# A change to a kernel

A Trainium2 kernel in Tile. Each change is traced through the code before it is run; then its result is given, and at the end why.

## The inputs

From the reference program:

~~~python
D_MODEL = 1024
BATCH = 1
SEQ = 1024
DEPTH = 1
GRID_W = 64
HEAD_DIM = 64
D_MIX = D_MODEL
C_WIDTH = D_MIX // 4
A_WIDTH = ((D_MIX - C_WIDTH) // 2 // HEAD_DIM) * HEAD_DIM
B_WIDTH = D_MIX - C_WIDTH - A_WIDTH
A_HEADS = A_WIDTH // HEAD_DIM
B_HEADS = B_WIDTH // HEAD_DIM
NA_KH = 8
NA_KW = 16
POOL_WINDOWS = (2, 4, 8, 16)
N_POOL_GROUPS = 4
POOL_CH = C_WIDTH // N_POOL_GROUPS
R_W = 32
R_A = 32
R_G = 64
DECAY_SCALE = math.exp(-0.5)
GN_EPS = 64e-5
IN_WIDTH = 3 * A_WIDTH + 3 * B_WIDTH + R_W + R_A + R_G + C_WIDTH
N_GROUPS = 4
EXPERTS_PER_GROUP = 8
N_EXPERTS = N_GROUPS * EXPERTS_PER_GROUP
TOP_K = 2
D_EXPERT = 512
MOE_BLOCK = 128
ALPHA = (2 * DEPTH) ** 0.25
BETA = (8 * DEPTH) ** -0.25
LN_EPS = 1e-5
NEG_INF = -1e30
kernel_name = "hybrid_natten_rwkv7_pool_hmoe_encoder"
~~~

The reference program's inputs, by name, type and shape:

~~~text
x: float32 [1, 1024, 1024]
c: float32 [1, 1024]
w_mod: float32 [1, 1024, 6144]
b_mod: float32 [1, 6144]
w_in: float32 [1, 1024, 2688]
na_rpb: float32 [1, 6, 15, 31]
rw_conv: float32 [1, 3, 1152]
rw_w0: float32 [1, 2, 384]
rw_w_up: float32 [1, 2, 32, 384]
rw_a0: float32 [1, 2, 384]
rw_a_up: float32 [1, 2, 32, 384]
rw_g_up: float32 [1, 64, 384]
rw_k_k: float32 [1, 384]
rw_k_a: float32 [1, 384]
rw_r_k: float32 [1, 6, 64]
rw_gn_gain: float32 [1, 384]
rw_gn_bias: float32 [1, 384]
pool_w: float32 [1, 4, 64, 64]
pool_scale: float32 [1, 256]
w_out: float32 [1, 1024, 1024]
ln1_gain: float32 [1, 1024]
ln1_bias: float32 [1, 1024]
ln2_gain: float32 [1, 1024]
ln2_bias: float32 [1, 1024]
moe_w_group: float32 [1, 1024, 4]
moe_b_group: float32 [1, 4]
moe_w_expert: float32 [1, 1024, 32]
moe_b_expert: float32 [1, 32]
moe_w_gate: float32 [1, 32, 1024, 512]
moe_w_up: float32 [1, 32, 1024, 512]
moe_w_down: float32 [1, 32, 512, 1024]
~~~

## The kernel

This version passes the check below. Parts that the changes do not touch are left out, as marked.

~~~python
import itertools
import math
from contextlib import ExitStack, nullcontext
import numpy as np
import concourse.bass as bass
import concourse.tile as tile
from concourse import mybir
F32 = mybir.dt.float32
F32R = mybir.dt.float32r
I32 = mybir.dt.int32
AF = mybir.ActivationFunctionType
OP = mybir.AluOpType
AX = mybir.AxisListType
PSUM = bass.MemoryType.PSUM
DRAM = bass.MemoryType.DRAM
D = 1024
S = 1024
NH = 384
# ... lines 19 to 21 left out
ALPHA = 2.0 ** 0.25
LN_EPS = 1e-5
GN_EPS = 64e-5
NB, NPRE, NX, NY, NP = 3, 3, 4, 3, 50
NEG = -1e30
_CONST_COLS = {}
def _consts():
    blocks = []
    pos = 0
    def add(name, a):
        nonlocal pos
        a = np.asarray(a, np.float32)
        assert a.shape[0] == 128
        _CONST_COLS[name] = (pos, a.shape[1])
        blocks.append(a)
        pos += a.shape[1]
# ... lines 38 to 68 left out
    cs = np.clip(q - 8, 0, 48)
    add("colmask", np.where((kc >= cs) & (kc < cs + 16), 0.0, NEG))
    t = np.arange(S)
    ed = np.zeros((128, 2, 16), np.float32)
    iv = np.zeros((128, 2), np.float32)
    for g, win in enumerate((2, 4, 8, 16)):
        lo = np.clip(t - win // 2, 0, S - 1)
        hi = np.clip(t + win // 2 - 1, 0, S - 1)
        rc = (1.0 / (hi - lo + 1)).astype(np.float32)
        rows = slice(64 * (g % 2), 64 * (g % 2) + 64)
        ed[rows, g // 2, :8] = rc[:8]
        ed[rows, g // 2, 8:] = rc[-8:]
        iv[rows, g // 2] = 1.0 / win
    add("pedge", ed.reshape(128, 32))
    add("pinv", iv)
    add("iota128", np.broadcast_to(np.arange(128), (128, 128)))
# ... lines 85 to 91 stand in the diff
    add("m3", np.broadcast_to((128 * np.arange(8)[:, None] + np.array([0, 32, 64])).reshape(1, 24), (128, 24)))
    add("before", np.broadcast_to(2 * np.arange(1, 16) + (3 - NPRE), (128, 15)))
    return np.ascontiguousarray(np.concatenate(blocks, axis=1))
XTB, WAT, WMB, UB, WB = 2, (3, 5, 7), 3, 2, 3
NPE, UACT, AHEAD = 2, 1, 2
_CONSTS = _consts()
_NCOL = _CONSTS.shape[1]
# ... lines 99 to 105 stand in the diff
F0, FS, SOLVE, INV, OUT = 17, ((1,), (1,), (1, 0)), 2, 13, 1
W0 = 3
class Builder:
    def __init__(self, nc, I, out):
        self.nc, self.I, self.out = nc, I, out
    def setup(self):
        nc, tc, I = self.nc, self.tc, self.I
        self.cp = self.ctx.enter_context(tc.tile_pool(name="cp", bufs=1))
        self.dram = self.ctx.enter_context(tc.tile_pool(name="dram", bufs=1, space=DRAM))
        cst = self.cst
        nc.sync.dma_start(cst[:, 0:256], I["consts"][:, 0:256])
        self.C = {k: cst[:, a:a + n] for k, (a, n) in _CONST_COLS.items()}
        self.C["iota32"] = self.C["iota128"][:, 0:32]
        eps = self.cp.tile([128, 4], F32, name="eps")
        nc.vector.memset(eps[:, 0:1], LN_EPS)
        nc.vector.memset(eps[:, 1:2], GN_EPS)
        nc.vector.memset(eps[:, 2:3], 0.0)
        self.eps = eps
    def columns(self):
        nc, I = self.nc, self.I
# ... lines 126 to 144 left out
        self.fc = self.cp.tile([128, 2, 3, 16], F32, name="fc")
    def split(self, pool, src, shape, tag, bufs, eng=None):
# ... lines 147 to 170 left out
    def mod_acc(self, pool, c0, n, acc, bufs, eng=None):
        nc, I = self.nc, self.I
# ... lines 173 to 180 left out
    def phase1(self):
        nc, tc, I, C = self.nc, self.tc, self.I, self.C
        ident = C["ident"]
        dt = lambda n, *s: self.dram.tile(list(s), F32, name=n)
        hd = self.hd = dt("hd", 18, 128, S)
        self.wd = dt("wd", 2, 3, 128, 2, 1040)
        self.zrd, self.bkd = dt("zrd", 3, 2, 128, 2048), dt("bkd", 3, 2, 128, 2048)
        self.vtd, self.bgd = dt("vtd", 3, 64, 16, 128), dt("bgd", 3, 128, 2, S)
        pool = lambda n, bufs=1, **k: tc.tile_pool(name=n, bufs=bufs, reuse_waits="tile", **k)
        with ExitStack() as ctx:
# ... lines 191 to 197 left out
            with pool("xs", 2, side="right") as xs:
# ... lines 199 to 204 left out
                bc = xs.tile([128, 2, 8], F32, name="bc", bufs=1)
# ... lines 206 to 227 left out
                pgs = [[ps.tile([128, 512], F32, name="pg", bufs=4) for _ in range(2)] for _ in range(2)]
                pgs.append([ps.tile([128, 512], F32, name="pt", bufs=3) for _ in range(2)])
                m1 = xs.tile([128, 2, 8], F32, name="m1", bufs=1)
                after = got.ins
                def modulate(k):
                    wm = xs.tile([128, 2, 8, 128], F32, name="wm", bufs=WMB)
                    acc = xs.tile([128, 2, 128], F32, name="acc")
# ... lines 235 to 251 left out
                    for i in range(2):
                        x, sh, sc = xnT[i][:, k, :], m1[:, 0, k:k + 1], m1[:, 1, k:k + 1]
# ... lines 254 to 283 left out
            def gemm(c0, evac):
                wh, wl = self.load_w(wp, c0)
                for nh in range(2):
                    pg = ps.tile([128, 512], F32, name="pg", bufs=4)
# ... lines 288 to 290 left out
            def heads(first, hp, part=(1, 0, 2)):
                for i in part:
                    h = st.tile([128, S], F32, name="h")
                    gemm(NH * (first + i) + 128 * hp,
                         lambda nh, ns, pg: nc.scalar.activation(h[:, ns], pg, AF.Copy,
                                                                 scale=0.125 if first + i == 0 else 1.0))
                    nc.sync.dma_start(hd[3 * (first + i) + hp], h)
            with pool("lb", side="right") as lb:
# ... lines 299 to 301 left out
                def done(n, evac, also=None):
# ... lines 303 to 329 left out
    def layer_norm(self, pool, src, dst, act=False):
# ... lines 331 to 343 left out
    def norm_rows(self, pool, src, sums, junk, dst, gain, bias, alone, out_sum):
        nc, n = self.nc, -1.0 / D
        mv = pool.tile([128, 4], F32, name="mv", bufs=6)
        if sums.shape[1] == 2:
            nc.vector.tensor_scalar(mv[:, 0:1], sums[:, 0:1], sums[:, 1:2], n, op0=OP.add, op1=OP.mult)
        else:
            nc.vector.tensor_scalar(mv[:, 0:1], sums, n, None, op0=OP.mult)
        nc.scalar.activation(junk, src, AF.Square, bias=mv[:, 0:1], accum_out=mv[:, 1:2])
        nc.scalar.activation(mv[:, 2:3], mv[:, 1:2], AF.Sqrt, bias=self.eps[:, 0:1], scale=1.0 / D)
        nc.vector.reciprocal(mv[:, 3:4], mv[:, 2:3])
        if alone:
            for h in range(2):
                c = slice(512 * h, 512 * h + 512)
                nc.vector.scalar_tensor_tensor(dst[:, c], src[:, c], mv[:, 0:1], gain[:, c], op0=OP.add, op1=OP.mult)
                nc.vector.scalar_tensor_tensor(dst[:, c], dst[:, c], mv[:, 3:4], bias[:, c], op0=OP.mult, op1=OP.add,
                                               accum_out=out_sum[:, h:h + 1] if out_sum is not None else None)
            return
        nc.vector.tensor_mul(mv[:, 1:2], mv[:, 0:1], mv[:, 3:4])
        nc.scalar.activation(dst, src, AF.Identity, bias=mv[:, 1:2], scale=mv[:, 3:4])
        nc.gpsimd.tensor_mul(dst, dst, gain)
        if out_sum is None:
            nc.vector.tensor_add(dst, dst, bias)
        else:
            nc.vector.scalar_tensor_tensor(dst, dst, 1.0, bias, op0=OP.mult, op1=OP.add, accum_out=out_sum)
    def mod_rest(self, mr, ps):
        nc, C = self.nc, self.C
        for i in range(4):
            for q in range(4):
                c0 = 2048 + 1024 * i + 256 * q
                acc = mr.tile([128, 256], F32, name="acc2")
# ... lines 374 to 383 left out
        nc, C = self.nc, self.C
# ... lines 385 to 409 left out
        for nh in range(2):
# ... lines 411 to 418 left out
        nc, I = self.nc, self.I
# ... lines 420 to 429 left out
        R = slice
# ... lines 431 to 434 left out
    def low_rank(self, lb, nh, pg):
        nc, ns, al = self.nc, slice(512 * nh, 512 * nh + 512), slice(32, 64)
# ... lines 437 to 445 left out
        nc.scalar.activation(t, pg, AF.Tanh, scale=0.5)
# ... lines 447 to 451 left out
    def lora(self, ps, lb):
        nc, C = self.nc, self.C
        for d in range(2):
            sig = lb.tile([128, 8, NH], F32, name="sig")
            for tt in range(8):
                pg = ps.tile([128, NH], F32, name="pg", bufs=4)
# ... lines 458 to 481 left out
    def natten_bias(self):
        nc, tc, I = self.nc, self.tc, self.I
        self.rpbd = self.dram.tile([90, 64, 128], F32, name="rpbd")
        with tc.tile_pool(name="rp", bufs=1) as rp:
# ... lines 486 to 490 left out
    def natten(self, hp, at, ps):
        nc, tc, C = self.nc, self.tc, self.C
        bank = self.bank
        bias = at.tile([128, 15, 64], F32, name="bias")
# ... lines 495 to 508 left out
                nc.tensor.transpose(pt[:, 128 * j:128 * j + 128], vT[:, 128 * c:128 * c + 128], C["ident"])
# ... lines 510 to 546 left out
                        nc.tensor.transpose(pt[:, 128 * j:128 * j + 128], p[:, 128 * (g + j):128 * (g + j) + 128], C["ident"])
# ... lines 548 to 569 left out
        nc, C = self.nc, self.C
# ... lines 571 to 584 left out
        nc.scalar.activation(sq, k, AF.Square, scale=self.kk_c[:, hp:hp + 1])
# ... lines 586 to 597 left out
        for nh in range(2):
# ... lines 599 to 612 left out
                nc.tensor.transpose(pv[:, 128 * j:128 * j + 128], v[:, 128 * tt:128 * tt + 128], C["ident"])
# ... lines 614 to 646 left out
        for nh in range(2):
# ... lines 648 to 661 left out
        nc, C = self.nc, self.C
# ... lines 663 to 684 left out
    def rwkv_solve(self, am, rp, first=False):
        nc, C = self.nc, self.C
# ... lines 687 to 701 left out
        T = rp.tile([128, 32, 32], F32, name="T")
# ... lines 703 to 717 left out
    def rwkv_inverse(self, am, t, rp, tp, ps):
        nc, C = self.nc, self.C
# ... lines 720 to 722 left out
        tt = tp.tile([128, 16, 2, 64], F32, name="tt", bufs=2)
# ... lines 724 to 737 left out
        for g in range(4):
            lo, y1 = self.lo, self.y1
# ... lines 740 to 743 left out
            py = ps.tile([128, 4, 64], F32, name="g")
# ... lines 745 to 758 left out
    def rwkv_scan(self, hp, am, tt, rp, ps, after, yp=None):
        nc, C = self.nc, self.C
# ... lines 761 to 777 left out
                    nc.tensor.transpose(pk[:, j], bk[:, j], C["ident"])
# ... lines 779 to 782 left out
        def direction(d):
# ... lines 784 to 814 left out
            for step in range(16):
# ... lines 816 to 819 left out
                fc = self.fc[:, d, hp, 4 * g + j:4 * g + j + 1]
# ... lines 821 to 869 left out
    def rwkv_out(self, hp, y, rp, ps, to=None):
        nc, C = self.nc, self.C
# ... lines 872 to 887 left out
        for nh in range(2):
            ns = slice(512 * nh, 512 * nh + 512)
# ... lines 890 to 895 left out
                self.gate = nc.tensor.transpose(pt[:, j], y[:, 4 * nh + j], C["ident"]).ins
# ... lines 897 to 904 left out
    def phase3_weights(self, p3, wp, mk):
        nc, I = self.nc, self.I
# ... lines 907 to 912 left out
        self.rows = p3.tile([128, 3, D], F32, name="rows")
# ... lines 914 to 922 left out
    def phase3(self, p3, wo, mk, ps):
        nc, tc, I, C = self.nc, self.tc, self.I, self.C
        rows = self.rows
        with ExitStack() as ctx:
            def first(x, **k):
                p = ctx.enter_context(tc.tile_pool(name=f"w{x}", bufs=1, reuse_waits="tile", **k))
# ... lines 929 to 933 left out
            wk = ctx.enter_context(tc.tile_pool(name="wk", bufs=2, reuse_waits="tile"))
# ... lines 935 to 937 left out
            def load(tt):
                ts = slice(128 * tt, 128 * tt + 128)
# ... lines 940 to 949 left out
            def project(tt):
# ... lines 951 to 961 left out
                sm = wk.tile([128, 4], F32, name="sm", bufs=4)
                for nh in range(2):
                    ns = slice(512 * nh, 512 * nh + 512)
                    pg = ps.tile([128, 512], F32, name="pg")
# ... lines 966 to 970 left out
                    nc.vector.scalar_tensor_tensor(t[:, ns], t[:, ns], ALPHA, pg, op0=OP.mult, op1=OP.add,
                                                   accum_out=sm[:, nh:nh + 1])
# ... lines 973 to 976 left out
            def norms(tt, x1, sm, cum):
                ts = slice(128 * tt, 128 * tt + 128)
# ... lines 979 to 989 left out
                        nc.tensor.transpose(pt[:, j], u[:, 128 * k:128 * k + 128], C["ident"])
                    nc.scalar.copy(uT[kh], pt)
                pl = ps.tile([128, 36], F32, name="pg" if tt >= PLG else "pl")
# ... lines 993 to 995 left out
            done = []
# ... lines 997 to 1006 left out
    def expert_parts(self, x, w, parts):
        for i in parts:
            src = self.I[("moe_w_gate", "moe_w_up", "moe_w_down")[i]][0, x]
            yield w[i], src.rearrange("(p k) n -> p k n", k=8) if i < 2 else src.rearrange("(j p) n -> p j n", p=128)
    def expert_load(self, x, w, parts):
        for dst, src in self.expert_parts(x, w, parts):
            self.nc.sync.dma_start(dst, src)
    def route_tile(self, tt, pl, cum, wk, ps):
        nc, C = self.nc, self.C
        V = nc.vector
        ix, pos, mx, ge = (self.rs[n] for n in ("ix", "pos", "mx", "ge"))
# ... lines 1018 to 1020 left out
        def first_max(src, n, m, i):
# ... lines 1022 to 1024 left out
            V.tensor_tensor_reduce(out=c, in0=c, in1=iota[:, 0:n], scale=1.0, scalar=1e30, op0=OP.add, op1=OP.min,
                                   accum_out=i)
# ... lines 1027 to 1030 left out
        pen = tile(4, "pen")
# ... lines 1032 to 1058 left out
        for j in range(2):
            c = tile(32, "c32")
            V.tensor_tensor_reduce(out=c, in0=pc[:, 0:32], in1=oh[j], scale=1.0, scalar=0.0, op0=OP.mult, op1=OP.add,
                                   accum_out=pos[:, j, tt:tt + 1])
# ... lines 1063 to 1070 left out
    def router(self, tc):
        nc, I = self.nc, self.I
        self.rtc = tc
        with ExitStack() as ctx:
            p = ctx.enter_context(tc.tile_pool(name="rt", bufs=1))
            ps = ctx.enter_context(tc.tile_pool(name="psr", bufs=2, space=PSUM))
            self.expert_load(2, (self.wg[2], self.wu[2], self.wd[2]), range(3))
            self.route(p, ps)
    def route(self, p, ps):
        nc, C = self.nc, self.C
        n = [0]
        def T(*shape, dt=F32):
            n[0] += 1
            return p.tile([128, *shape], dt, name=f"rt{n[0]}")
        V = nc.vector
        S1 = V.tensor_single_scalar
        bc = lambda a, m: a[:, :, None].to_broadcast([128, a.shape[1], m])
# ... lines 1088 to 1093 stand in the diff
        nbi = T(33, dt=I32)
        V.tensor_copy(nbi, cnt)
        S1(nbi, nbi, 127, op=OP.add)
        S1(nbi, nbi, 7, op=OP.arith_shift_right)
        nA, nV, hot, nB, key = T(33), T(33), T(33), T(33), T(33)
        V.tensor_copy(nA, nbi)
        V.tensor_scalar(hot, cnt, 128.0, None, op0=OP.is_gt)
        V.scalar_tensor_tensor(nA, C["kbase"], 0.0, nA, op0=OP.is_ge, op1=OP.add)
        V.scalar_tensor_tensor(nA, nA, 1.0, hot, op0=OP.subtract, op1=OP.mult)
        V.tensor_sub(nV, nA, hot)
        V.scalar_tensor_tensor(key, cnt, -32.0, C["kbase"], op0=OP.mult, op1=OP.add)
        V.scalar_tensor_tensor(nB, cnt, 0.0, hot, op0=OP.is_gt, op1=OP.subtract)
        V.scalar_tensor_tensor(nB, C["kbase"], NPRE - 0.5, nB, op0=OP.is_gt, op1=OP.mult)
        tot = T(2)
# ... lines 1108 to 1114 left out
        V.tensor_reduce(col(3), w[E], axis=AX.X, op=OP.add)
        V.tensor_scalar(col(5), col(3), 2.0, float(3 - NPRE) + 4096.0, op0=OP.mult, op1=OP.add)
        V.scalar_tensor_tensor(col(5), hot[E, 32:33], -4096.0, col(5), op0=OP.mult, op1=OP.add)
        oh = T(32)
        V.tensor_scalar(oh[E], C["ident"][E, 0:32], col(5), None, op0=OP.mult)
        pz = ps.tile([128, 512], F32, name="pg", bufs=4)
        nc.tensor.matmul(pz[0:32, 96:128], C["ones"][E, 0:32], oh[E], start=True, stop=True)
        di, dj = T(16, dt=I32), T(16, dt=I32)
        row, un = T(16), T(16)
        V.tensor_copy(di, fl(self.rs["pos"]))
        S1(dj, di, 127, op=OP.bitwise_and)
        V.tensor_copy(row, dj)
        ohr, ohs = T(16, 128), T(16, 128, dt=F32R)
        for j in range(16):
            last = nc.gpsimd.tensor_scalar(ohr[:, j], C["iota128"], row[:, j:j + 1], None, op0=OP.is_equal)
            nc.scalar.activation(ohs[:, j], ohr[:, j], AF.Copy, scale=C["orow1"][:, j:j + 1])
        S1(di, di, 7, op=OP.arith_shift_right)
        V.tensor_copy(un, di)
# ... lines 1133 to 1140 stand in the diff
        V.tensor_reduce(col(1), w[E], axis=AX.X, op=OP.add)
        V.tensor_scalar(w[E, 0:15], C["before"][E], col(1), None, op0=OP.is_le)
        V.tensor_reduce(col(2), w[E, 0:15], axis=AX.X, op=OP.add)
        V.scalar_tensor_tensor(col(2), col(2), tot[E, 0:1], col(1), op0=OP.min, op1=OP.add)
        V.tensor_scalar(w[E], pz[E, 96:128], col(1), None, op0=OP.is_le)
        V.tensor_reduce(col(1), w[E], axis=AX.X, op=OP.add)
        V.scalar_tensor_tensor(col(2), col(1), float(NPRE), col(2), op0=OP.add, op1=OP.add)
        V.scalar_tensor_tensor(col(2), col(2), ec(3), ec(2), op0=OP.mult, op1=OP.add)
        V.scalar_tensor_tensor(q[E, 6:7], col(0), 1.0, ec(4), op0=OP.add, op1=OP.subtract)
        V.scalar_tensor_tensor(q[E, 7:8], col(3), 1.0, ec(4), op0=OP.add, op1=OP.subtract)
# ... lines 1151 to 1153 left out
        V.scalar_tensor_tensor(col(4), col(7), 64.0, col(6), op0=OP.mult, op1=OP.add)
        oh = T(32)
        V.tensor_scalar(oh[E], C["ident"][E, 0:32], col(4), None, op0=OP.mult)
        nc.tensor.matmul(pz[:, 64:96], C["ones"][E], oh[E], start=True, stop=True)
        pos, m8 = T(8), T(8)
# ... lines 1159 to 1164 stand in the diff
        pa, mm = T(16), T(16)
        V.tensor_reduce(pa, ohe, axis=AX.X, op=OP.add)
        V.tensor_copy(di, pa)
        S1(dj, di, 63, op=OP.bitwise_and)
        V.tensor_copy(pa, dj)
        S1(di, di, 6, op=OP.arith_shift_right)
# ... lines 1171 to 1175 left out
        blk = T(16, NP, dt=F32R)
        V.tensor_tensor(blk, bc(pa, NP), C["iota128"][:, None, 0:NP].to_broadcast([128, 16, NP]), op=OP.is_equal)
        pi = ps.tile([128, 512], F32, name="pg", bufs=4)
        for j in range(16):
            nc.tensor.matmul(pi[:, 0:NP], ohs[:, j], blk[:, j], start=j == 0, stop=j == 15)
# ... lines 1181 to 1183 left out
        V.tensor_scalar(ex[E], ty[E], 1.0, None, op0=OP.min)
        V.scalar_tensor_tensor(ty[E], ex[E], ec(1), ty[E], op0=OP.mult, op1=OP.add)
        ohp, ohn = T(8, NP), T(NP)
        V.tensor_tensor(ohp[E], C["iota128"][E, None, 0:NP].to_broadcast([32, 8, NP]),
                        pos[E, :, None].to_broadcast([32, 8, NP]), op=OP.is_equal)
        V.tensor_tensor(ohp[E], ohp[E], ty[E, :, None].to_broadcast([32, 8, NP]), op=OP.mult)
        V.tensor_reduce(ohn[E], ohp[E].rearrange("p a b -> p b a"), axis=AX.X, op=OP.add)
        nc.tensor.matmul(pz[0:1, 0:NP], C["ones"][E, 0:1], ohn[E], start=True, stop=True)
        cd = self.code
        cs, ce, cl = cd[0:1, 0:NP], cd[0:1, NP:2 * NP], cd[0:1, 2 * NP:3 * NP]
        V.tensor_copy(cl, pz[0:1, 0:NP])
        V.tensor_tensor(cl[:, 0:NPRE], cl[:, 0:NPRE], low, op=OP.max)
        S1(cs, cl, 3, op=OP.bitwise_and)
        S1(ce, cl, 2, op=OP.arith_shift_right)
        S1(cl, cs, 1, op=OP.min)
# ... lines 1199 to 1225 stand in the diff
        self.setup()
        self.mixd = self.dram.tile([7, 128, S], F32, name="mixd")
        self.phase1()
        pool = lambda n, **k: tc.tile_pool(name=n, bufs=1, reuse_waits="tile", **k)
        with pool("ps2", space=PSUM) as ps0:
            with ExitStack() as left:
                rp = left.enter_context(pool("rw"))
                class ps:
                    tile = staticmethod(lambda shape, dt, name: ps0.tile(shape, dt, name=name, bufs=2))
                with pool("ri", side="right") as ri, pool("at", side="right") as at:
                    self.lo = ri.tile([128, 4, 128], F32, name="lo")
                    self.y1 = ri.tile([128, 4, 128], F32, name="y1")
                    self.sn = [[rp.tile([128, 128], F32, name=f"sn{d}{i}") for i in range(2)] for d in range(2)]
                    for t in [self.lo, self.y1] + self.sn[0] + self.sn[1]:
# ... lines 1240 to 1251 left out
                mk = wo.enter_context(tc.tile_pool(name="mk", bufs=2, reuse_waits="tile", side="right"))
# ... lines 1253 to 1255 left out
                gates = self.gates[-G_STEPS - 1:-1], self.gates[-1], self.gate
# ... lines 1257 to 1262 left out
    def plan(self, am, ri, rp, ps, bank, fill):
# ... lines 1264 to 1270 left out
        tt = self.rwkv_inverse(am[0], t, ri, rp, ps)
# ... lines 1272 to 1301 left out
        self.gates.append(self.gate)
        self.y = y
    def experts(self):
        nc, I = self.nc, self.I
        ctx = ExitStack()
# ... lines 1307 to 1315 stand in the diff
        hT = sb("m_hT", [128, 512])
        pgu = [pt(f"m_pgu{i}") for i in range(2)]
        pT = [pt(f"m_pT{i}") for i in range(2)]
# ... lines 1319 to 1325 stand in the diff
            sems[n] = ctx.enter_context(nc.semaphore("m_" + n))
        sem = sems.__getitem__
        W = [I["moe_w_gate"][0], I["moe_w_up"][0], I["moe_w_down"][0]]
        SIZES = ((3, 128), (2, 64), (1, 32))
        SURE = S * 2 // 128
        def size(e, g):
            return e.snap(e.value_load(code[0:1, g:g + 1], min_val=0, max_val=3))
# ... lines 1333 to 1344 left out
        def go_on(e, g, new, end, step):
            if g + 1 < SURE:
                step(g + 1)
            elif g + 1 == NP:
                end()
            else:
                with e.If(new == 0):
                    end()
                with e.If(new > 0):
                    step(g + 1)
        def pipeline(e, rows, head, down, turn):
# ... lines 1356 to 1366 left out
            by_size(e, c, lambda t: rows(0, t))
            step(0, None, c)
        def wait(e, name, v):
            if v:
                e.wait_ge(sem(name), v)
        with nc.Block() as blk:
            @blk.sync
            def _(e):
                sent = []
                def load(dst, src, name, n, on=None):
                    if len(sent) >= 2:
                        e.wait_ge(*sent[-2])
                    e.dma_start(dst, src, cond=on).then_inc(sem(name), 16)
                    sent.append((sem(name), 16 * n))
                def finish(g):
# ... lines 1382 to 1394 stand in the diff
                    if g < NPRE:
                        for x in "GUD":
                            e.sem_inc(sem(f"{x}{b}"), 16)
                    else:
                        on = e.snap(e.value_load(code[0:1, 2 * NP + g:2 * NP + g + 1], min_val=0, max_val=1)) > 0
                        ev = e.snap(e.value_load(code[0:1, NP + g:NP + g + 1], min_val=0, max_val=31))
                        gu = lambda w: w[bass.ds(ev, 1)].rearrange("o (p k) n -> p (o k) n", k=8)
                        wait(e, "gu1", max(g - NB + 1, 0))
                        load(wg[b], gu(W[0]), f"G{b}", n, on)
                        load(wu[b], gu(W[1]), f"U{b}", n, on)
                        wait(e, "y1", max(g - NB + 1, 0))
                        load(wd[b], W[2][bass.ds(ev, 1)].rearrange("o (j p) n -> p (o j) n", p=128), f"D{b}", n, on)
# ... lines 1407 to 1413 stand in the diff
                c = []
                def gather(g, c):
                    by_size(e, c, lambda t: e.indirect_dma_start(
                        out=xg[0:t, g % NX], out_offset=None, in_=self.u2d, in_offset=off(idx[0:t, g:g + 1]),
                        bounds_check=S - 1, oob_is_err=False).then_inc(sem(f"xg{g % NX}"), 16))
# ... lines 1419 to 1428 stand in the diff
                def step(g, c):
                    rows_out(g, c[0])
                    if g + NX < NP:
                        c = c + [size(e, g + NX)]
                        def refill():
# ... lines 1434 to 1445 stand in the diff
                def rows(g, t):
                    e.wait_ge(sem(f"xg{g % NX}"), 16 * (g // NX + 1))
                    for hf in range(2):
                        for j in range(4):
                            k = 4 * hf + j
                            i = e.transpose(pT[hf][:, t * j:t * j + t], xg[0:t, g % NX, k:D:8], ident[0:t, 0:t])
                        i.then_inc(sem(f"T{hf}"), 1)
                def parts(b, t):
                    return (((0, wu[b], 0), (64, wg[b], 0)) if t == 64 else
                            ((0, wu[b], 0), (32, wu[b], 256), (64, wg[b], 0), (96, wg[b], 256)))
                def head(g, t):
                    b, n = g % NB, g // NB + 1
                    e.wait_ge(sem("xT"), 2 * g + 2)
# ... lines 1459 to 1467 left out
                    else:
                        n = 8 * t
                        e.sem_inc(sem("gu0"), 1)
# ... lines 1471 to 1473 left out
                        i.then_inc(sem("gu1"), 1)
                def turn(g, t):
# ... lines 1476 to 1479 left out
                    i.then_inc(sem("ht"), 1)
                def down(g, t):
                    b = g % NB
                    e.wait_ge(sem("hs"), g + 1)
                    wait(e, "e0", g)
                    wait(e, "e1", g)
                    e.wait_ge(sem(f"D{b}"), 16 * (g // NB + 1))
                    if t == 128:
                        for f in range(4):
                            for nh in range(2):
                                i = mm(py[nh], hT[:, 128 * f:128 * f + 128], wd[b][:, f, 512 * nh:512 * nh + 512],
                                       start=f == 0, stop=f == 3)
                                if f == 3:
                                    i.then_inc(sem(f"y{nh}"), 1)
                    else:
                        n = 8 * t
                        for a in range(64 // t):
                            for j in range(n // 128):
                                f = a * n // 128 + j
                                for o in range(0, 128, t):
                                    c = o // t * n
                                    i = mm(py[0][o:o + t, 0:n], hT[:, 64 * j + t * a:64 * j + t * a + t],
                                           wd[b][:, f, c:c + n], start=f == 0, stop=f == 3)
                                    if f == 3 and o in (64 - t, 128 - t):
                                        i.then_inc(sem(f"y{o // 64}"), 1)
                pipeline(e, rows, head, down, turn)
            def evac_T(e, g, t, hf):
                e.wait_ge(sem(f"T{hf}"), g + 1)
                (e.tensor_copy if hf else e.copy)(
                    xT[:, 4 * hf:4 * hf + 4, 0:t],
                    pT[hf][:, 0:4 * t].rearrange("p (k t) -> p k t", k=4)).then_inc(sem("xT"), 1)
            def out(e, g, t, q):
# ... lines 1512 to 1524 stand in the diff
                def head(g, t):
                    if t == 128:
                        for q in range(2):
                            e.wait_ge(sem(f"gu{q}"), g + 1)
                            e.activation(sil[:, 256 * q:256 * q + 256], pgu[q][:, 0:256], AF.Silu).then_inc(sem("sil"), 1)
                    else:
                        e.wait_ge(sem("gu1"), g + 1)
                        e.activation(sil[0:64, 0:8 * t], pgu[0][64:128, 0:8 * t], AF.Silu).then_inc(sem("sil"), 2)
                def turn(g, t):
# ... lines 1534 to 1541 stand in the diff
                    wait(e, "ht", g)
                    if t == 128:
                        for q in range(2):
                            e.wait_ge(sem("sil"), 2 * g + 1 + q)
                            c = slice(256 * q, 256 * q + 256)
                            e.tensor_mul(h[:, c], sil[:, c], pgu[q][:, 256:512]).then_inc(sem("h"), 1)
                    else:
                        n = 8 * t
# ... lines 1550 to 1592 stand in the diff
        "moe_b_expert", "moe_w_gate", "moe_w_up", "moe_w_down"]
def build(nc, I, out):
    dram = lambda n, shape, dt=F32: nc.dram_tensor(n, shape, dt, kind="Internal").ap()
# ... lines 1596 to 1610 stand in the diff
    with ExitStack() as ctx:
        sb = lambda n, shape: ctx.enter_context(nc.sbuf_tensor(n, shape, F32)).ap()
        at = lambda t: nc.lookup_mloc(t.tensor).addr
        sbr = lambda n, shape: ctx.enter_context(nc.sbuf_tensor(n, shape, F32, side="right")).ap()
        w0, w1 = b.placed
        mark = sb("mark", [128, 8])
        sb("gap", [128, (at(w0) - at(mark)) // 4 - 8])
        assert at(sb("hold0", [128, 12288])) == at(w0)
        mark = sbr("markr", [128, 8])
        n = (at(mark) - at(w1)) // 4 - 12288
        assert n >= NX * D
        b.xg = sbr("m_xg", [128, NX, D])
        sbr("gapr", [128, n - NX * D])
        assert at(sbr("hold1", [128, 12288])) == at(w1)
        b.wg, b.wu, b.wd = zip(*[b.expert_views(w[:, 0:12288].rearrange("p (i n) -> p i n", i=3))
                                 for w in (w0, w1, sb("w2", [128, 12288]))])
        with tile.TileContext(nc, schedule_with_timeline_sim=True) as tc:
# ... lines 1628 to 1635 stand in the diff
    import concourse.bacc as bacc
    from concourse.bass_utils import run_bass_kernel_spmd
    nc = bacc.Bacc("TRN2", target_bir_lowering=False, num_devices=1)
    arrays, I = {}, {}
    for name in _INS + ["consts"]:
        a = _CONSTS if name == "consts" else np.ascontiguousarray(inputs[name])
        arrays[f"in_{name}_dram"] = a
        I[name] = nc.dram_tensor(f"in_{name}_dram", a.shape, mybir.dt.from_np(a.dtype), kind="ExternalInput").ap()
    out = nc.dram_tensor("out_0_dram", (1, S, D), F32, kind="ExternalOutput").ap()
# ... lines 1645 to 1647 left out
~~~

## The check

Each version is built for the chip and then run in the instruction-level simulator with its race detector on. The run must end, and the outputs must be finite and agree with the reference within bounds. A version can fail by a data race, a semaphore race, a deadlock, NaN or inf, wrong values, a read of memory that it has not written, or a refusal by the build. The simulator fills memory that was never written with NaN and refuses most reads of bytes that still belong to an earlier tile. Tile gives a tile its slot at its first write; tiles of one tag take their slots in the order in which the code first writes them, while other ready work may be reordered; a deadlock over slots is found when the kernel is built.

## Change 1, to the kernel above

~~~diff
--- before.py
+++ after.py
@@ -85,7 +85,7 @@
     add("stri", p[:, None] < p[None, :])
     add("tok1", p[:, None] + 1)
     add("orow1", 2 * (p[:, None] + 128 * (np.arange(16) % 8)[None, :]) + np.arange(16)[None, :] // 8 + 1)
-    add("pen", np.where(p[:, None] == 0, [[1.0, 2 * S + 1]], 4096.0))
+    add("pen", np.where(p[:, None] == 0, [[1.0]], 4096.0))
     e33 = np.concatenate([np.broadcast_to(np.arange(32), (128, 32)), p[:, None]], axis=1)
     add("kbase", e33 - 1e6 * (e33 == 0))
     add("ecol", np.stack([p, 4 * p, np.where(p < NPRE, p, 0), p >= NPRE, p == 0], axis=1))
@@ -99,7 +99,7 @@
 NSV = 3
 BEGIN = 14
 MB, LA = 2, 2
-NL, FAL, DGV = 2, 7, 2
+LONE = 6
 ALONE, BEHIND, PLG = 6, 1, 6
 WOE = (0,) * 8
 G_STEPS, G_PER, G_LAST = 6, 1, 8
@@ -1088,6 +1088,7 @@
         fl = lambda a: a.rearrange("p a b -> p (a b)")
         cnt = self.rs["cnt"]
         E = slice(0, 32)
+        V.memset(self.leps, LN_EPS / ALPHA ** 2)
         low = p.tile([1, NPRE], I32, name="low")
         for x in range(NPRE):
             nc.gpsimd.memset(low[:, x:x + 1], 4 * x + 1)
@@ -1133,8 +1134,15 @@
         ohe = T(16, 32)
         V.tensor_tensor(ohe, C["iota32"][:, None, :].to_broadcast([128, 16, 32]), bc(fl(self.rs["ix"]), 32),
                         op=OP.is_equal)
+        ge, mx = self.rs["ge"], self.rs["mx"]
+        pg, d, gates = T(8), T(8), T(2, 8)
+        nc.scalar.activation(ge, ge, AF.Exp)
         with self.rtc.issue_after(last.ins):
+            nc.gpsimd.tensor_sub(d, mx[:, 1], mx[:, 0])
+            nc.gpsimd.tensor_add(ge[:, :, 0:2], ge[:, :, 0:2], ge[:, :, 2:4])
+            nc.gpsimd.tensor_add(pg[:, :, None], ge[:, :, 0:1], ge[:, :, 1:2])
             nc.gpsimd.memset(self.xg, 0.0)
+        nc.scalar.activation(d, d, AF.Exp)
         V.scalar_tensor_tensor(w[E], key[E, 0:32], key[E, 32:33], nA[E, 0:32], op0=OP.is_lt, op1=OP.mult)
         V.tensor_reduce(col(0), w[E], axis=AX.X, op=OP.add)
         V.scalar_tensor_tensor(w[E], C["iota32"][E], ec(0), nB[E, 0:32], op0=OP.is_lt, op1=OP.mult)
@@ -1159,6 +1167,10 @@
         V.tensor_scalar(pos[E], C["iota32"][E, 0:8], col(6), None, op0=OP.add)
         V.tensor_scalar(m8[E], C["iota32"][E, 0:8], col(7), 2.0, op0=OP.add, op1=OP.mult)
         V.scalar_tensor_tensor(pos[E], m8[E], tot[E, 1:2], pos[E], op0=OP.min, op1=OP.add)
+        V.scalar_tensor_tensor(pg, d, 1.0, pg, op0=OP.add, op1=OP.mult)
+        V.tensor_scalar(pg, pg, ALPHA, None, op0=OP.mult)
+        V.reciprocal(gates[:, 0], pg)
+        V.tensor_mul(gates[:, 1], gates[:, 0], d)
         base = T(32)
         V.tensor_copy(base, pz[:, 64:96])
         V.tensor_mul(ohe, ohe, base[:, None, :].to_broadcast([128, 16, 32]))
@@ -1199,27 +1211,17 @@
         new = p.tile([1, NP], I32, name="new")
         V.tensor_tensor(new[:, 0:NP - NB], ce[:, NB:NP], ce[:, 0:NP - NB], op=OP.not_equal)
         V.tensor_tensor(cl[:, NB:NP], cl[:, NB:NP], new[:, 0:NP - NB], op=OP.mult)
-        emp, gat, trash = T(NP), T(NP), T(NP)
-        nc.gpsimd.tensor_scalar(trash, C["iota128"][:, 0:NP], C["pen"][:, 1:2], None, op0=OP.add)
+        emp, gat = T(NP), T(NP)
         ii = self.idx
         V.tensor_scalar(emp, pi[:, 0:NP], 0.0, C["pen"][:, 0:1], op0=OP.is_equal, op1=OP.mult)
         V.scalar_tensor_tensor(gat, pi[:, 0:NP], -1.0, emp, op0=OP.add, op1=OP.add)
-        V.tensor_copy(ii[:, NP:2 * NP], gat)
-        S1(ii[:, 0:NP], ii[:, NP:2 * NP], 1, op=OP.arith_shift_right)
-        V.scalar_tensor_tensor(emp, pi[:, 0:NP], 0.0, trash, op0=OP.is_equal, op1=OP.mult)
-        V.scalar_tensor_tensor(gat, pi[:, 0:NP], -1.0, emp, op0=OP.add, op1=OP.add)
-        V.tensor_copy(ii[:, NP:2 * NP], gat)
-        ge, mx = self.rs["ge"], self.rs["mx"]
-        nc.scalar.activation(ge, ge, AF.Exp)
-        pg, d, gates = T(8), T(8), T(2, 8)
-        nc.gpsimd.tensor_add(ge[:, :, 0:2], ge[:, :, 0:2], ge[:, :, 2:4])
-        nc.gpsimd.tensor_add(pg[:, :, None], ge[:, :, 0:1], ge[:, :, 1:2])
-        nc.gpsimd.tensor_sub(d, mx[:, 1], mx[:, 0])
-        nc.scalar.activation(d, d, AF.Exp)
-        V.scalar_tensor_tensor(pg, d, 1.0, pg, op0=OP.add, op1=OP.mult)
-        V.reciprocal(gates[:, 0], pg)
-        V.tensor_mul(gates[:, 1], gates[:, 0], d)
-        nc.sync.dma_start(self.gate_d, fl(gates))
+        V.tensor_copy(ii, gat)
+        S1(ii, ii, 1, op=OP.arith_shift_right)
+        blg = T(16, NP)
+        nc.gpsimd.tensor_tensor(blg, blk.bitcast(F32), bc(fl(gates), NP), op=OP.mult)
+        for j in range(16):
+            nc.tensor.matmul(pi[:, 64:64 + NP], ohr[:, j], blg[:, j], start=j == 0, stop=j == 15)
+        nc.scalar.copy(self.gs, pi[:, 64:64 + NP])
     def mixer(self, ctx, tc):
         nc = self.nc
         self.ctx, self.tc = ctx, tc
@@ -1307,9 +1309,12 @@
         sb = lambda n, shape, dt=F32: ctx.enter_context(nc.sbuf_tensor(n, shape, dt)).ap()
         pt = lambda n: ctx.enter_context(nc.psum_tensor(n, [128, 512], F32)).ap()
         wg, wu, wd = self.wg, self.wu, self.wd
-        self.x1_late = [w.rearrange("p (t k) n -> p t (k n)", k=2) for w in wu[1:]]
-        idx, code, ident, xg = self.idx, self.code, self.C["ident"], self.xg
+        idx, code, ident, xg, gs = self.idx, self.code, self.C["ident"], self.xg, self.gs
         y = sb("m_y", [128, NY, D])
+        g2 = sb("m_g2", [128, D])
+        ls = sb("m_ls", [128, 8, 16])
+        gain, bias = self.late[:, 0], self.late[:, 1]
+        acc = [w[:, 2 * i:2 * i + 2].rearrange("p k n -> p (k n)") for w in (wg[0], wu[0]) for i in range(4)]
         xT = sb("m_xT", [128, 8, 128])
         sil = sb("m_sil", [128, 512])
         h = sb("m_h", [128, 512])
@@ -1319,7 +1324,8 @@
         ph = pt("m_ph")
         py = [pt(f"m_py{i}") for i in range(2)]
         sems = {}
-        names = ["T0", "T1", "xT", "gu0", "gu1", "sil", "h", "ht", "hs", "y0", "y1", "e0", "e1", "late"]
+        names = ["T0", "T1", "xT", "gu0", "gu1", "sil", "h", "ht", "hs", "y0", "y1", "e0", "e1", "late", "g2", "gm", "done", "o", "v"]
+        names += [f"l{i}" for i in range(8)] + [f"f{x}" for x in ("stat", "sd", "rs", "n", "g", "a")]
         names += [f"{w}{b}" for w in "GUD" for b in range(NB)]
         names += [f"xg{b}" for b in range(NX)] + [f"sc{b}" for b in range(NY)]
         for n in names:
@@ -1382,13 +1388,8 @@
                     for x in sent[-3:]:
                         e.wait_ge(*x)
                     wait(e, "T1", g + 1)
-                    late = [self.rows_d[3]] + [I[n][0:1, :].to_broadcast([128, D]) for n in ("ln2_gain", "ln2_bias")]
-                    for i, src in enumerate(late + [self.x1d[0:128, :]]):
-                        e.dma_start(self.late[:, i], src).then_inc(sem("late"), 16)
-                    wait(e, "gu1", g - (g - 1) % NB + 1)
-                    e.dma_start(self.x1_late[0][:, 0:NL], self.x1d[128:128 + 128 * NL, :].rearrange("(t p) d -> p t d", p=128)
-                                ).then_inc(sem("late"), 16)
-                    e.wait_ge(sem("late"), 80)
+                    for i, n in enumerate(("ln2_gain", "ln2_bias")):
+                        e.dma_start(self.late[:, i], I[n][0:1, :].to_broadcast([128, D])).then_inc(sem("late"), 16)
                 def step(g):
                     b, n = g % NB, g // NB + 1
                     new = size(e, g + 1) if SURE <= g + 1 < NP else None
@@ -1407,7 +1408,15 @@
                     m = len(sent)
                     go_on(e, g, new, lambda: finish(g), step)
                     del sent[m:]
+                e.dma_start(g2, self.rows_d[3]).then_inc(sem("g2"), 16)
                 step(0)
+                e.wait_ge(sem("done"), 1)
+                for tt in range(8):
+                    e.dma_start(acc[tt], self.x1d[128 * tt:128 * tt + 128, :]).then_inc(sem(f"l{tt}"), 16)
+                for tt in range(8):
+                    e.wait_ge(sem("fa"), tt + 1)
+                    e.dma_start(self.out[0, 128 * tt:128 * tt + 128, :], acc[tt]).then_inc(sem("o"), 16)
+                e.wait_ge(sem("o"), 128)
             @blk.gpsimd
             def _(e):
                 off = lambda a: bass.IndirectOffsetOnAxis(ap=a, axis=0)
@@ -1419,10 +1428,17 @@
                 def rows_out(g, c):
                     def send(t):
                         e.wait_ge(sem("e0"), g + 1)
+                        if g == 0:
+                            e.wait_ge(sem("g2"), 16)
+                        e.tensor_mul(y[0:t, g % NY, 0:512], y[0:t, g % NY, 0:512], g2[0:t, 0:512]
+                                     ).then_inc(sem("gm"), 1)
+                        e.wait_ge(sem("gm"), g + 1)
                         e.wait_ge(sem("e1"), g + 1)
+                        if g:
+                            landed(g - 1)
                         e.indirect_dma_start(
-                            out=self.ys_d, out_offset=off(idx[0:t, NP + g:NP + g + 1]), in_=y[0:t, g % NY], in_offset=None,
-                            bounds_check=2 * S + NPRE - 1, oob_is_err=False).then_inc(sem(f"sc{g % NY}"), 16)
+                            out=self.x1d, out_offset=off(idx[0:t, g:g + 1]), in_=y[0:t, g % NY], in_offset=None,
+                            bounds_check=S - 1, oob_is_err=False, compute_op=OP.add).then_inc(sem(f"sc{g % NY}"), 16)
                     by_size(e, c, send)
                 def landed(g):
                     wait(e, f"sc{g % NY}", 16 * (g // NY + 1))
@@ -1434,12 +1450,17 @@
                             wait(e, "T1", g + 1)
                             gather(g + NX, c[NX])
                         if_any(e, c[NX], g + NX, refill)
-                    go_on(e, g, c[1] if g + 1 < NP else None, lambda: [landed(k) for k in range(g - NY + 1, g + 1)],
+                    go_on(e, g, c[1] if g + 1 < NP else None, lambda: landed(g),
                           lambda k: step(k, c[1:]))
                 for g in range(NX):
                     c.append(size(e, g))
                     gather(g, c[g])
                 step(0, c)
+                e.sem_inc(sem("done"), 1)
+                e.wait_ge(sem("late"), 32)
+                for tt in range(LONE):
+                    e.wait_ge(sem("fn"), tt + 1)
+                    e.tensor_mul(acc[tt], acc[tt], gain).then_inc(sem("fg"), 1)
             @blk.tensor
             def _(e):
                 mm = e.matmul
@@ -1512,13 +1533,20 @@
                 e.wait_ge(sem(f"y{q}"), g + 1)
                 if g >= NY:
                     e.wait_ge(sem(f"sc{g % NY}"), 16 * (g // NY))
-                copy = e.tensor_copy if q else e.copy
+                def gated(p, r, n):
+                    c = slice(r, r + n)
+                    if q:
+                        return e.scalar_tensor_tensor(y[0:t, g % NY, c], p, gs[0:t, g:g + 1], g2[0:t, c],
+                                                      op0=OP.mult, op1=OP.mult)
+                    return e.activation(y[0:t, g % NY, c], p, AF.Copy, scale=gs[0:t, g:g + 1])
+                if q and g == 0:
+                    e.wait_ge(sem("g2"), 16)
                 if t == 128:
-                    i = copy(y[:, g % NY, 512 * q:512 * q + 512], py[q])
+                    i = gated(py[q], 512 * q, 512)
                 else:
                     n = 8 * t
                     for j in range(64 * q // t, 64 * (q + 1) // t):
-                        i = copy(y[0:t, g % NY, n * j:n * j + n], py[0][t * j:t * j + t, 0:n])
+                        i = gated(py[0][t * j:t * j + t, 0:n], n * j, n)
                 i.then_inc(sem(f"e{q}"), 1)
             @blk.scalar
             def _(e):
@@ -1534,8 +1562,17 @@
                     n = 512 if t == 128 else 4 * t
                     e.wait_ge(sem("ht"), g + 1)
                     e.copy(hT[:, 0:n], ph[:, 0:n]).then_inc(sem("hs"), 1)
+                def scale(tt):
+                    e.wait_ge(sem("frs"), tt + 1)
+                    e.activation(acc[tt], acc[tt], AF.Identity, bias=ls[:, tt, 13:14], scale=ls[:, tt, 15:16]
+                                 ).then_inc(sem("fn"), 1)
                 e.activation(sil[0:1, 0:1], ident[0:1, 0:1], AF.Silu)
                 pipeline(e, lambda g, t: evac_T(e, g, t, 0), head, lambda g, t: out(e, g, t, 0), turn)
+                for tt in range(8):
+                    e.wait_ge(sem("fstat"), tt + 1)
+                    e.activation(ls[:, tt, 14:15], ls[:, tt, 13:14], AF.Sqrt, bias=self.leps).then_inc(sem("fsd"), 1)
+                    if 0 < tt <= LONE:
+                        scale(tt - 1)
             @blk.vector
             def _(e):
                 def head(g, t):
@@ -1550,43 +1587,47 @@
                         e.wait_ge(sem("sil"), 2 * g + 2)
                         e.tensor_mul(h[0:64, 0:n], sil[0:64, 0:n], pgu[0][0:64, 0:n]).then_inc(sem("h"), 2)
                 pipeline(e, lambda g, t: evac_T(e, g, t, 1), head, lambda g, t: out(e, g, t, 1), None)
+                own = [0]
+                def after(i, name=None):
+                    own[0] += 1
+                    i.then_inc(sem("v"), 1)
+                    e.wait_ge(sem("v"), own[0])
+                def stats(tt):
+                    e.wait_ge(sem(f"l{tt}"), 16)
+                    e.bn_stats(ls[:, tt, 0:6], acc[tt][:, 0:512]).then_inc(sem("v"), 1)
+                    own[0] += 1
+                    after(e.bn_stats(ls[:, tt, 6:12], acc[tt][:, 512:D]))
+                    e.bn_aggr(ls[:, tt, 12:14], ls[:, tt, 0:12].rearrange("p (a b) -> p a b", a=2)
+                              ).then_inc(sem("fstat"), 1)
+                def rstd(tt):
+                    e.wait_ge(sem("fsd"), tt + 1)
+                    if tt < LONE:
+                        after(e.reciprocal(ls[:, tt, 15:16], ls[:, tt, 14:15]))
+                        e.scalar_tensor_tensor(ls[:, tt, 13:14], ls[:, tt, 12:13], -1.0, ls[:, tt, 15:16],
+                                               op0=OP.mult, op1=OP.mult).then_inc(sem("frs"), 1)
+                    else:
+                        e.reciprocal(ls[:, tt, 15:16], ls[:, tt, 14:15]).then_inc(sem("frs"), 1)
+                def add(tt):
+                    if tt < LONE:
+                        e.wait_ge(sem("fg"), tt + 1)
+                        e.tensor_add(acc[tt], acc[tt], bias).then_inc(sem("fa"), 1)
+                        return
+                    e.wait_ge(sem("frs"), tt + 1)
+                    after(e.scalar_tensor_tensor(acc[tt], acc[tt], ls[:, tt, 12:13], gain, op0=OP.subtract, op1=OP.mult))
+                    e.scalar_tensor_tensor(acc[tt], acc[tt], ls[:, tt, 15:16], bias, op0=OP.mult, op1=OP.add
+                                           ).then_inc(sem("fa"), 1)
+                for tt in range(8):
+                    if tt == 0:
+                        e.wait_ge(sem("late"), 32)
+                    stats(tt)
+                    if tt:
+                        rstd(tt - 1)
+                    if tt > 2:
+                        add(tt - 3)
+                rstd(7)
+                for tt in range(5, 8):
+                    add(tt)
         ctx.close()
-    def final(self, tc):
-        nc, I = self.nc, self.I
-        with ExitStack() as ctx:
-            cp = ctx.enter_context(tc.tile_pool(name="fc", bufs=1))
-            wk = ctx.enter_context(tc.tile_pool(name="fw", bufs=3))
-            ps = ctx.enter_context(tc.tile_pool(name="fp", bufs=6, space=PSUM))
-            self.eps = cp.tile([128, 1], F32, name="eps")
-            nc.vector.memset(self.eps, LN_EPS)
-            gt = cp.tile([128, 16], F32, name="gt")
-            nc.sync.dma_start(gt, self.gate_d)
-            dg = cp.tile([128, 16, 128], F32, name="dg")
-            for i in range(16):
-                i = 8 * (i % 2) + i // 2
-                (nc.vector if i % 8 < DGV else nc.gpsimd).tensor_scalar_mul(dg[:, i], self.C["ident"], gt[:, i:i + 1])
-            rows = self.late
-            yall = [w.rearrange("p (t j k) n -> p t j (k n)", t=2, j=2) for w in self.wg + self.wu[:1]]
-            fall = self.wd[0:2]
-            for tt in range(8):
-                ts = slice(128 * tt, 128 * tt + 128)
-                ys = yall[tt // 2][:, tt % 2]
-                nc.sync.dma_start(ys, self.ys_d[256 * tt:256 * tt + 256, :].rearrange("(t j) n -> t j n", j=2))
-                x = self.x1_late[(tt - 1) // 4][:, (tt - 1) % 4] if tt else rows[:, 3]
-                if tt > NL:
-                    nc.sync.dma_start(x, self.x1d[ts, :])
-                f, o = fall[tt // 4][:, tt % 4], ys[:, 0]
-                sm = wk.tile([128, 2], F32, name="sm")
-                for nh in range(2):
-                    ns = slice(512 * nh, 512 * nh + 512)
-                    pf = ps.tile([128, 512], F32, name="pf")
-                    for j in range(2):
-                        nc.tensor.matmul(pf, dg[:, tt + 8 * j], ys[:, j, ns], start=j == 0, stop=j == 1)
-                    nc.vector.tensor_mul(f[:, ns], pf, rows[:, 0, ns])
-                    nc.vector.scalar_tensor_tensor(f[:, ns], x[:, ns], ALPHA, f[:, ns], op0=OP.mult, op1=OP.add,
-                                                   accum_out=sm[:, nh:nh + 1])
-                self.norm_rows(wk, f, sm, ys[:, 1], o, rows[:, 1], rows[:, 2], tt >= FAL, None)
-                nc.sync.dma_start(self.out[0, ts, :], o)
 _INS = ["x", "c", "w_mod", "b_mod", "w_in", "na_rpb", "rw_conv", "rw_w0", "rw_w_up", "rw_a0", "rw_a_up", "rw_g_up",
         "rw_k_k", "rw_k_a", "rw_r_k", "rw_gn_gain", "rw_gn_bias", "pool_w", "pool_scale", "w_out",
         "ln1_gain", "ln1_bias", "ln2_gain", "ln2_bias", "moe_w_group", "moe_b_group", "moe_w_expert",
@@ -1596,15 +1637,15 @@
     b = Builder(nc, I, out)
     b.x1d = dram("x1_s", (S, D))
     b.u2d = dram("u2_s", (S, D))
-    b.ys_d = dram("ys_s", (2 * S + NPRE, D))
     b.rows_d = dram("rows_s", (4, 128, D))
-    b.gate_d = dram("gate_s", (128, 16))
     keep = ExitStack()
     b.cst = keep.enter_context(nc.sbuf_tensor("cst", [128, _NCOL], F32)).ap()
     rs = keep.enter_context(nc.sbuf_tensor("rs", [128, 113], F32)).ap()
     b.rs = {n: rs[:, 16 * i:16 * i + 16].rearrange("p (j t) -> p j t", j=2) for i, n in enumerate(("ix", "pos", "mx"))}
     b.rs.update(ge=rs[:, 48:80].rearrange("p (t g) -> p t g", g=4), cnt=rs[:, 80:113])
-    b.idx = keep.enter_context(nc.sbuf_tensor("m_idx", [128, 2 * NP], I32)).ap()
+    b.idx = keep.enter_context(nc.sbuf_tensor("m_idx", [128, NP], I32)).ap()
+    b.gs = keep.enter_context(nc.sbuf_tensor("m_gs", [128, NP], F32)).ap()
+    b.leps = keep.enter_context(nc.sbuf_tensor("m_le", [128, 1], F32)).ap()
     b.code = keep.enter_context(nc.sbuf_tensor("m_code", [1, 3 * NP], I32)).ap()
     with tile.TileContext(nc, schedule_with_timeline_sim=True) as tc, ExitStack() as ctx:
         b.mixer(ctx, tc)
@@ -1628,8 +1669,6 @@
             b.router(tc)
         b.late = b.xg
         b.experts()
-        with tile.TileContext(nc, schedule_with_timeline_sim=True) as tc:
-            b.final(tc)
     keep.close()
     return b
 def kernel(**inputs):
~~~

### Trace

1. The hunks, in order.
- `pen` shrinks to one column; later `_CONST_COLS` offsets shift by one.
- `LONE = 6` replaces `NL, FAL, DGV`.
- VectorE memsets the new `self.leps` to `LN_EPS / ALPHA ** 2`.
- The gate arithmetic on `ge`, `mx`, `pg`, `d` moves earlier and `pg` takes a factor `ALPHA`.
- `idx` keeps only gather rows; new `blg`; 16 matmuls into `pi[:, 64:114]`; copy into `self.gs`.
- `experts`: new `g2`, `ls`, `gain`/`bias` in `late` (which is `xg`), `acc` as views of `wg[0]`, `wu[0]`; new semaphores `g2 gm done o v l0..l7 f*`.
- Sync: `finish` loads gain and bias only; loads `g2`; loads, then stores, `acc`.
- GpSimd: multiplies `y` by `g2`, scatter-adds into `x1d`, raises `done`, multiplies by `gain`.
- `out` applies the gate; ScalarE and VectorE run the last layer norm.
- `final`, `ys_d`, `gate_d` go; `gs`, `leps` are allocated.

2. Values. Old: LN(ALPHA·x + g2·Σ gate·y) with `LN_EPS`. New: `x1d` gains g2·(gate/ALPHA)·y, and the epsilon is divided by ALPHA², so the normalised result is equal. `gates[:, 0]` is 1/(ALPHA(1+d)pg) and `gates[:, 1]` is that times `d`; both carry 1/ALPHA. `ohr[:, j]` is the one-hot of the row in the block and `blg[:, j]` the gate at the block column, so `gs[r, g]` is the slot's gate and 0 for an empty slot. `fl(gates)` is choice-major, matching `orow1`'s `// 8`.

3. PSUM `pi`. Does the second `start=j == 0` spoil columns 0:50? The Trainium skill, page "PSUM — Partial Sum Buffer", states that the first matmul clears bits, not data. The first group is issued whole beforehand, so its sums stay. Columns 64:114 fit the bank, and Tile orders the engines within this pool tile. The `pg` tile from `T(8)` is named `rtN` in SBUF and does not share the PSUM tag. `blk.bitcast(F32)` is an SBUF read on GpSimd, 4 bytes to 4 bytes.

4. Indices. An empty slot gets -1 + 4096, shifted to 2047, above `bounds_check=S - 1`, so it is dropped. On partition 0 it gets -1 + 1 = 0: the block adds into row 0 a row scaled by `gs` = 0, finite because the gather fetched `u2d` row 0. Could row 0 repeat inside one DMA? Rows fill from `pos & 127` upward, so an empty row 0 means an empty block, and a token appears once per expert. Indices stay unique.

5. Scatter order. `landed(g - 1)` waits `sc{(g-1)%3}`: g=1 needs `sc0` ≥ 16, g=4 needs `sc0` ≥ 32, g=16 needs `sc0` ≥ 96. One accumulate is in flight at a time, as the Trainium skill, page "DMA: Bandwidth & Descriptors", requires for accumulating DMAs on the same bytes. The end's `landed(g)` covers all earlier scatters through that chain. `gm` has one incrementer and is waited at g+1 before the DMA reads `y`. The multiply on columns 0:512 follows `e0`; VectorE writes 512:1024 (for t=64, j=1; for t=32, j=2,3). `g2` is waited by both readers at g=0.

6. `acc` over `wg[0]`, `wu[0]`. `wg` views are `p k n` with k=8, n=512, so two k give 1024 columns; eight tiles, 4096 floats per weight, exact. The loads wait `done` ≥ 1, raised after `landed(g)`; that scatter waited `e0`/`e1` ≥ g+1, which follow `y0`/`y1`, which follow TensorE's `down(g)`, which waited `hs` and so the last gate/up reads. Weight loads were waited in `finish` through `sent[-3:]` and by TensorE. `done` is a sequencer increment behind a sequencer wait, with no engine write to cover. The `x1d` reads sit behind the same wait.

7. `late` over `xg[:, 0:2]`. `finish` waits `T1` ≥ g+1, so the last transposes out of `xg` are complete. Gathers are issued only for blocks of nonzero size, and at least 16 blocks exist, so the first four are real and each was waited by `rows`. Two DMAs share `late`; both waiters, GpSimd and VectorE at tt=0, wait for 32, the full count. The removed `wait_ge(late, 80)` is replaced by these.

8. The tail for deadlock. VectorE order: stats0, stats1, rstd0, stats2, rstd1, stats3, rstd2, add0, …, stats7, rstd6, add4, rstd7, add5, add6, add7. ScalarE: sqrt0, sqrt1, scale0, sqrt2, scale1, …, sqrt6, scale5, sqrt7. `rstd(tt-1)` needs sqrt(tt-1), which stands behind scale(tt-3), needing rstd(tt-3), done earlier. add0 needs `fg` ≥ 1, from scale0, behind sqrt1 and rstd0, both earlier. `fn` and `fg` end at 6; add6 and add7 wait `frs` ≥ 7 and 8, raised by their own engine. `fa` rises in tile order to 8, `o` to 128. No cycle forms.

9. The tail for races.
- `bn_stats` pair: `own` counts 2, `v` is waited at 2 before `bn_aggr`. All increments come from one engine, and the total is the only value waited.
- `ls[:, tt, 13]`: ScalarE's Sqrt reads it; VectorE overwrites it after `fsd` ≥ tt+1; `scale` reads after `frs`.
- `ls[:, tt, 12]`, written by `bn_aggr`, is read in `rstd` after `fsd`, which followed `fstat`.
- `acc[tt]`: load, `l{tt}`, stats, `fstat`→`fsd`→`frs`, scale, `fn`, gain, `fg`, add, `fa`, store. For tt=6,7 `after` separates the two writes.
Each edge has its wait. The values follow: bias −mean·rstd with scale rstd for tt<6, and (x−mean)·gain·rstd+bias otherwise.

10. Unwritten reads. `leps`, `gs` and `idx` are written in the router context before `experts`. With t<128, `out` reads `gs[0:t]` beside PSUM partitions t·j; one tensor input is in PSUM, and `gs` and `g2` both start at partition 0. The passing copy already shifted these partitions; the scale pointer at partition 0 against an input at 32 is new on ScalarE, and the Trainium skill does not say whether that is refused. `rows_d[3]` has its writer in lines left out. Dropped gather rows hold the zero fill or earlier tokens, and now never reach an output.

11. Space per partition: `g2` 4096, `ls` 512, `gs` 200, `leps` 4, `idx` −200 bytes; `blg` 3200 less `trash` 200 in the router. The total cannot be formed, since `placed` is left out; `gap` is computed from addresses and absorbs the 4 bytes. Twenty more semaphores give about 49 names, within the 256 on the core, of which some are reserved.

12. Weighing. No printed line shows a certain fault. The remaining risks are a build refusal over space or a new operand, and a race on `x1d`. The riskiest new access is the accumulating scatter into `x1d`, closed by `landed(g - 1)` before each send and by `e.wait_ge(sem("done"), 1)` before the reload. The forecast is a pass.

Verdict before the run: it passes the check (chance of passing: 62 in 100).

### Result

The version passed the check.

## Why change 1 passed

A near version failed with a data race:

~~~text
RaceCondition: Single-core race (core 0)
READ(m_y) without proper synchronization with prior op WRITE(m_y) which is Pool instruction #374, but this READ is only synchronized with Pool instructions through #369. The current op is SDMA packets on SWDGE queue 0 (qPoolDynamic) engines 0,1,2,3,4,5,6,7,8,9,10,11,12,13,14,15 (#26 on engine 0).
Prior Instruction I-13688 :  PL TensorTensor wait:S[m_g2]>=16 out=[dt.float32@m_y_set:[[3072, 32], [1, 512]]] in=[dt.float32@m_y_set:[[3072, 32], [1, 512]], dt.float32@m_g2_set:[[1024, 32], [1, 512]]] op=AluOpType.mult 
[cut]
~~~

From that version to this one (the hunks that bear on the fault; 2 others are left out):

~~~diff
--- before.py
+++ after.py
@@ -1325,5 +1325,5 @@
         py = [pt(f"m_py{i}") for i in range(2)]
         sems = {}
-        names = ["T0", "T1", "xT", "gu0", "gu1", "sil", "h", "ht", "hs", "y0", "y1", "e0", "e1", "late", "g2", "done", "o"]
+        names = ["T0", "T1", "xT", "gu0", "gu1", "sil", "h", "ht", "hs", "y0", "y1", "e0", "e1", "late", "g2", "gm", "done", "o", "v"]
         names += [f"l{i}" for i in range(8)] + [f"f{x}" for x in ("stat", "sd", "rs", "n", "g", "a")]
         names += [f"{w}{b}" for w in "GUD" for b in range(NB)]
@@ -1431,5 +1431,7 @@
                         if g == 0:
                             e.wait_ge(sem("g2"), 16)
-                        e.tensor_mul(y[0:t, g % NY, 0:512], y[0:t, g % NY, 0:512], g2[0:t, 0:512])
+                        e.tensor_mul(y[0:t, g % NY, 0:512], y[0:t, g % NY, 0:512], g2[0:t, 0:512]
+                                     ).then_inc(sem("gm"), 1)
+                        e.wait_ge(sem("gm"), g + 1)
                         e.wait_ge(sem("e1"), g + 1)
                         if g:
~~~

The easiest place to break is `send` on GpSimd. `e.tensor_mul(y[0:t, g % NY, 0:512], ...)` rewrites half of each row, and the same engine then issues the `indirect_dma_start` that reads `y[0:t, g % NY]`. The rule is that a DMA reading what its issuing engine just wrote needs a wait that covers that write's completion, or an explicit drain, before it. The message enforces it. The Trainium skill, page "GPSIMD Engine Reference", agrees: completion gates whatever waits on the semaphore and does not hold back the next Pool instruction.

`.then_inc(sem("gm"), 1)` and `e.wait_ge(sem("gm"), g + 1)` supply that order. `gm` has one incrementer, one count per `send`.

The near version lacks both. Its message names READ(m_y) by SWDGE packets against Pool instruction #374, with the read synchronized only through #369. The prior instruction I-13688 is a `TensorTensor` multiply of `m_y` by `m_g2` carrying `wait:S[m_g2]>=16`, so g = 0; `[[3072, 32], [1, 512]]` is t = 32, 512 columns, row pitch NY·D = 3072. The reader is likely the scatter into `x1d`, the one printed DMA that reads `y`.

In the kernel before the change the scatter also read `y`, but ScalarE and VectorE were its printed writers, covered by `e0` and `e1`. Neither version was run on a chip.

The trace in hindsight. Step 5 decided it: it found `gm` waited at g+1 before the DMA reads `y`, though step 12 ranked the `x1d` accumulate as riskier than this edge. Step 11 is false twice. "Twenty more semaphores": 5 + 8 + 6 = 19, and 30 + 19 = 49. "absorbs the 4 bytes": `cst` loses the `pen` column, so 200 + 4 − 200 − 4 = 0 before padding. Steps 4, 6 and 7 rested on left-out lines (position counting, `pipeline`, `by_size`, `expert_views`), step 10 on the writer of `rows_d[3]`. The result settles that the build accepts the space and the `gs` scale pointer against shifted PSUM partitions; on a chip that is not run.

To carry over. When a change in a hand-synchronized block adds a GpSimd write to a buffer just before a GpSimd-issued DMA reads it, check that the write carries `then_inc` and that the engine waits on that count before issuing the DMA, or that an explicit drain stands between them. The older waits on other engines' semaphores do not cover the new writer.
